# A change to a kernel

A Trainium2 kernel in raw Bass. Each change is traced through the code before it is run; then its result is given, and at the end why.

## The inputs

From the reference program:

~~~python
D_MODEL = 1024
BATCH = 1
SEQ = 1024
DEPTH = 1
N_MIXERS = 3
RMS_EPS = 1e-6
BLOCK = 128
NEG = -1e30
SWA_HEAD_DIM = 64
SWA_HEADS = D_MODEL // SWA_HEAD_DIM
SWA_KV_HEADS = SWA_HEADS // 8
SWA_GROUP = SWA_HEADS // SWA_KV_HEADS
WINDOW = 128
SB_HEAD_DIM = 64
SB_HEADS = D_MODEL // SB_HEAD_DIM
RET_QK_DIM = 256
RET_HEADS = D_MODEL // RET_QK_DIM
RET_V_DIM = 2 * RET_QK_DIM
D_FF = 4 * D_MODEL
N_A = len(range(0, DEPTH, N_MIXERS))
N_B = len(range(1, DEPTH, N_MIXERS))
N_C = len(range(2, DEPTH, N_MIXERS))
DEPTH_2 = 2
GRID_W = 64
CTX_LEN = 256
EPS = 1e-6
A_WIDTH = D_MODEL // 2
A_CONV_W = 31
B_GROUPS = 4
B_WIDTH = D_MODEL // 2
B_GROUP_DIM = B_WIDTH // B_GROUPS
C_WIDTH = D_MODEL // 2
C_CONV_W = 3
HEAD_DIM = 64
N_Q_HEADS = (D_MODEL // 2) // HEAD_DIM
N_KV_HEADS = max(N_Q_HEADS // 4, 1)
Q_GROUP = N_Q_HEADS // N_KV_HEADS
ATT_WIDTH = N_Q_HEADS * HEAD_DIM
KV_WIDTH = N_KV_HEADS * HEAD_DIM
ROPE_BASE = 10000.0
NEG_INF = -1e30
EVEN_MIX = A_WIDTH + B_WIDTH
def setup_inputs(seed=0):
    out = dict(first_inputs(seed))
    for name, value in second_inputs(seed + 1).items():
        if name != "x":
            out[name + "_2"] = value
    return out
def setup_inputs(seed=0):
    import zlib
    import numpy as np
    out = dict(_drawn_inputs(seed))
    spreads = {}
    factors = {'attn_norm': 5.591,
     'mlp_norm': 3.002,
     'final_norm': 2.846,
     'swa_sinks': 10.853,
     'ctx_2': 45.437,
     'c_ctx_2': 2.942,
     'e_norm_2': 8.0,
     'e_b_mod_2': 5.342,
     'e_a_conv_b_2': 8.0,
     'e_a_ln_g_2': 8.0,
     'e_a_ln_b_2': 8.0,
     'e_a_pw_b_2': 8.0,
     'o_norm_2': 7.615,
     'o_b_mod_2': 3.609,
     'o_sink_2': 8.0,
     'final_norm_2': 24.672}
    for name, (base, spread) in spreads.items():
        noise = np.random.default_rng([zlib.crc32(name.encode()), seed]).standard_normal(out[name].shape)
        drawn = base * np.exp(spread * noise) if base else spread * noise
        out[name] = __import__('jax').numpy.asarray(drawn.astype(out[name].dtype))
    for name, factor in factors.items():
        out[name] = (out[name] * factor).astype(out[name].dtype)
    return out
~~~

## The kernel

This version passes the check below. Parts that the changes do not touch are left out, as marked.

~~~python
from contextlib import ExitStack
import concourse.bass as bass
from concourse import mybir
ALU = mybir.AluOpType
ACT = mybir.ActivationFunctionType
F32 = mybir.dt.float32
F32R = mybir.dt.float32r
BF16 = mybir.dt.bfloat16
P = 128
D = 1024
KC = D // P
SEQ = 1024
# ... lines 13 to 59 left out
def build(nc, t):
# ... lines 61 to 69 left out
    with es:
# ... lines 71 to 97 left out
        def load_unit(sp, u):
            if u >= R:
                sp.wait_ge(units_begun, u - R + 2)
            sp.dma_start(raw[:, u % R, :], t["wstream"][u]).then_inc(raw_loaded[u % R], 16)
        def loads(sp, first, last):
            lo = W0[first] + R - 1 if W0[first] else 2
            for u in range(lo, min(W0[last] + dict(STAGES)[last] + R - 1, UNITS)):
                load_unit(sp, u)
        def split_hi(act, u):
            if u < UNITS:
                act.wait_ge(raw_loaded[u % R], (u // R + 1) * 16)
                act.copy(wH[:, u % R, :], raw[:, u % R, :]).then_inc(weights_hi, 1)
        def split_lo(eng, u):
            if u < UNITS:
                eng.wait_ge(weights_hi, u + 1)
                eng.tensor_tensor(wL[:, u % R, :], raw[:, u % R, :], wH[:, u % R, :].bitcast(F32), ALU.subtract)\
                    .then_inc(weights_split, 1)
# ... lines 115 to 164 left out
        class Norm:
# ... lines 166 to 238 left out
            def pe_cols(self, pe, ti, count):
                n = self.tiles[ti][1]
                pe.wait_ge(squares_added, self.squares.added0 + self.squares.FREE + count)
                for b in range(n // P):
                    m = pe.matmul(bank(self.sum_banks[ti])[:, b:b + 1], self.squares.acc[:, ti, b * P:b * P + P],
                                  inv_d[:, 0:1], start=True, stop=True)
                m.then_inc(norm_sems["sq_used"], 1)
            def pe_spread(self, pe, ti):
                n = self.tiles[ti][1]
                self.wait(pe, "diag_ready", ti + 1)
                pe.matmul(bank(self.sum_banks[ti], n), ones[:], self.sq[:, ti, 0:n], start=True, stop=True)\
                    .then_inc(norm_sems["spread" if self.scaled else "rstd_ready"], 1)
# ... lines 251 to 466 left out
        def qkv_sp(sp):
            for part, loaded in enumerate(x_loaded):
# ... lines 469 to 471 left out
                if part == 1:
                    load_unit(sp, 0)
                    load_unit(sp, 1)
            for u in range(2, 8):
                load_unit(sp, u)
# ... lines 477 to 489 left out
        def qkv_act(act):
# ... lines 491 to 498 left out
            split_hi(act, 0)
            split_hi(act, 1)
# ... lines 501 to 504 left out
            split_hi(act, 2)
# ... lines 506 to 521 left out
            for j in range(3, 12):
                high(j)
                split_hi(act, qkv_split(j))
        def qkv_dve(dve):
# ... lines 526 to 528 left out
            split_lo(dve, 0)
# ... lines 530 to 532 left out
            split_lo(dve, 1)
# ... lines 534 to 540 left out
            split_lo(dve, 2)
# ... lines 542 to 567 left out
            for j in range(3, 12):
                low(j)
                split_lo(dve, qkv_split(j))
        def qkv_pe(pe):
            pe.wait_ge(consts_set, 3)
            norm1.pe_cols(pe, 0, KC)
            norm1.pe_spread(pe, 0)
            def between(pe, j, k):
                if (j, k) == (0, COLS1_AT):
                    norm1.pe_cols(pe, 1, 2 * KC)
                if (j, k) == (2, 0):
                    norm1.pe_spread(pe, 1)
# ... lines 580 to 931 left out
        def heads_pe(pe):
# ... lines 933 to 949 left out
            for j, (v, f, ti) in enumerate(WO_TILES):
                u, half = WO_U + v, v // 4
                for k in range(4):
                    if k % 2 == 0:
                        yield wo_piece(j) - 1 + k // 2
                    if (j, k) == (WO_TAIL + 2, 1):
                        norm2.pe_cols(pe, 0, WO_TAIL - 15)
                    if (j, k) == (WO_TAIL + 3, 2):
                        norm2.pe_spread(pe, 0)
# ... lines 959 to 971 left out
        def heads_act(act):
            for c in range(4):
                for ti in range(2):
# ... lines 975 to 977 left out
                    if ti == 0:
                        split_hi(act, 8 + c)
            for j, (v, f, ti) in enumerate(WO_TILES):
# ... lines 981 to 983 left out
                for w in range(8):
                    if j == split_tile(w):
                        split_hi(act, WO_U + w + 2)
# ... lines 987 to 989 left out
        def heads_dve(dve):
            for c in range(4):
# ... lines 992 to 997 left out
                split_lo(dve, 8 + c)
            for j, (v, f, ti) in enumerate(WO_TILES):
# ... lines 1000 to 1004 left out
                for w in range(8):
                    if j == split_tile(w):
                        split_lo(dve, WO_U + w + 2)
# ... lines 1008 to 1026 left out
        def heads_sp(sp):
            for c in range(2):
                yield 8 * c + 1
                load_unit(sp, 8 + c)
            yield 17
            load_unit(sp, WO_U)
            yield 25
            load_unit(sp, WO_U + 1)
# ... lines 1035 to 1037 left out
            for v in range(8):
                yield wo_piece(begin_tile(v)) - 1
                load_unit(sp, WO_U + 2 + v)
# ... lines 1041 to 1147 left out
        def norm4_spread(pe, ti):
            if ti < 2:
                pe.wait_ge(rms_step, 3 * ti + 2)
            norm4.pe_spread(pe, ti)
# ... lines 1152 to 1171 left out
        def mlp_sp(sp):
            for q in range(0, QUARTERS):
                for i in range(0, 4):
                    for s in range(2):
                        load_unit(sp, base + R - 1 + 16 * q + 2 * i + s)
# ... lines 1177 to 1184 left out
                for i in range(0, 4):
                    for s in range(2):
                        load_unit(sp, base + R - 1 + 16 * q + 8 + 2 * i + s)
# ... lines 1188 to 1225 left out
        def mlp_act(act):
# ... lines 1227 to 1229 left out
            split_hi(act, base)
# ... lines 1231 to 1237 left out
            split_hi(act, base + 1)
# ... lines 1239 to 1244 left out
            split_hi(act, base + 2)
# ... lines 1246 to 1258 left out
            for j in range(2, 16):
                hidden_tile(0, j)
                split_hi(act, base + up_split(j))
# ... lines 1262 to 1264 left out
            def hidden(q):
                for j in range(16):
                    hidden_tile(q, j)
                    if j % 2:
                        split_hi(act, base + 2 + 16 * q + j // 2)
            for q in range(0, QUARTERS - 1):
                if q:
                    hidden(q)
                for i in range(0, 4):
                    for s in range(2):
                        split_hi(act, base + 2 + 16 * q + 8 + 2 * i + s)
# ... lines 1276 to 1282 left out
            for j in range(13):
                square(j)
                if down3_split(j):
                    split_hi(act, base + 56 + down3_split(j))
            act.activation(rms_cols[:, 2, 0:1], eps[:, 0:1], ACT.Sqrt)
            square(13)
            split_hi(act, E0)
# ... lines 1290 to 1293 left out
            split_hi(act, E0 + 1)
# ... lines 1295 to 1298 left out
            split_hi(act, E0 + 2)
# ... lines 1300 to 1306 left out
        def mlp_dve(dve):
# ... lines 1308 to 1311 left out
            split_lo(dve, base)
# ... lines 1313 to 1322 left out
            split_lo(dve, base + 1)
# ... lines 1324 to 1330 left out
            split_lo(dve, base + 2)
# ... lines 1332 to 1358 left out
            for j in range(2, 16):
                hidden_tile(0, j)
                split_lo(dve, base + up_split(j))
# ... lines 1362 to 1365 left out
            def hidden(q):
                for j in range(16):
                    hidden_tile(q, j)
                    if j % 2:
                        split_lo(dve, base + 2 + 16 * q + j // 2)
                    if j % 4 == 3:
                        modulations(q, j // 4)
            def down(q):
                for i in range(0, 4):
                    for s in range(2):
# ... lines 1376 to 1380 left out
                        split_lo(dve, base + 2 + 16 * q + 8 + 2 * i + s)
# ... lines 1382 to 1406 left out
            for j in range(14):
                residual(j)
                add(j)
                if down3_split(j):
                    split_lo(dve, base + 56 + down3_split(j))
            split_lo(dve, E0)
# ... lines 1413 to 1423 left out
            split_lo(dve, E0 + 1)
# ... lines 1425 to 1433 left out
            split_lo(dve, E0 + 2)
# ... lines 1435 to 1445 left out
        def mlp_pe(pe):
            pe.sem_inc(up_drained, 4)
            pe.sem_inc(down_drained, 4)
            def between(pe, j, k):
                if (j, k) == (0, 3):
                    norm2.pe_cols(pe, 1, 16)
                if (j, k) == (0, 7):
                    norm2.pe_spread(pe, 1)
# ... lines 1454 to 1508 left out
        def ein_sp(sp):
# ... lines 1510 to 1522 left out
            load_unit(sp, E0 + 2)
# ... lines 1524 to 1527 left out
            for u in range(E0 + 3, E0 + 20 + R - 1):
                load_unit(sp, u)
        def ein_act(act):
# ... lines 1531 to 1542 left out
            for s in range(2):
                split_hi(act, E0 + 3 + s)
            for i in range(1, HALF):
                act.wait_ge(ci_ready, i + 1)
                for s, (dst, func) in enumerate(((sig, ACT.Sigmoid), (val, ACT.Copy))):
                    for ti, (c0, n) in enumerate(TILES2):
                        drain(i, s, ti, dst[:, c0:c0 + n], func)
                    split_hi(act, E0 + 3 + 2 * i + s)
            act.wait_ge(ci_ready, HALF + 1)
            for v in range(4):
# ... lines 1553 to 1556 left out
                split_hi(act, E0 + 11 + v)
# ... lines 1558 to 1575 left out
            for i in range(0, 4):
                for s, buf in enumerate((sig, val)):
# ... lines 1578 to 1580 left out
                    if 2 * i + s < 7:
                        split_hi(act, E0 + 15 + 2 * i + s)
# ... lines 1583 to 1591 left out
        def ein_dve(dve):
# ... lines 1593 to 1632 left out
            for v in range(20):
# ... lines 1634 to 1641 left out
                if v:
                    split_lo(dve, E0 + v + 2)
# ... lines 1644 to 1691 left out
        def four_sp(sp):
# ... lines 1693 to 1696 left out
            for i, g in enumerate(order):
                if i == 2:
                    for u in range(W0["dft"] + 2, W0["pw"] + 2):
                        load_unit(sp, u)
                if i == 6:
                    load_unit(sp, W0["eout"])
                if i == 7:
                    load_unit(sp, W0["eout"] + 1)
# ... lines 1705 to 1797 left out
        def four_act(act):
# ... lines 1799 to 1815 left out
            split_hi(act, W0["dft"] + 2)
# ... lines 1817 to 1820 left out
            for j, (ti, c) in enumerate(jobs):
# ... lines 1822 to 1827 left out
                if j == 5:
                    split_hi(act, W0["dft"] + 3)
            split_hi(act, W0["dft"] + 4)
            split_hi(act, W0["dft"] + 5)
            for j, (b, o, n, g, dst, scale) in enumerate(fjobs):
# ... lines 1833 to 1836 left out
                if j in (3, 7, 15):
                    split_hi(act, W0["fw"] + (3, 7, 15).index(j))
            for j, (yc, gc, bias, ti) in enumerate(mjobs):
                act.wait_ge(mix_v, j + 1)
                act.copy(tile_of(yH, yc, ti), gv[:, j % 3, 0:TILES2[ti][1]]).then_inc(y_hi, 1)
                if j in (14, 20):
                    split_hi(act, W0["eout"] + (14, 20).index(j))
        def four_dve(dve):
# ... lines 1845 to 1854 left out
            split_lo(dve, W0["dft"] + 2)
# ... lines 1856 to 1862 left out
            split_lo(dve, W0["dft"] + 3)
# ... lines 1864 to 1868 left out
            split_lo(dve, W0["dft"] + 4)
            split_lo(dve, W0["dft"] + 5)
            for j, (b, o, n, g, dst, scale) in enumerate(fjobs):
# ... lines 1872 to 1874 left out
                if j in (3, 7, 15):
                    split_lo(dve, W0["fw"] + (3, 7, 15).index(j))
# ... lines 1877 to 1881 left out
            for j, (yc, gc, bias, ti) in enumerate(mjobs):
# ... lines 1883 to 1895 left out
                if j in (15, 21):
                    split_lo(dve, W0["eout"] + (15, 21).index(j))
# ... lines 1898 to 1928 left out
        def eout_act(act):
            for j in range(19):
                eout_square(act, j)
                if eout_split(j):
                    split_hi(act, W0["eout"] + eout_split(j))
            act.activation(rms_cols[:, 2, 0:1], eps[:, 0:1], ACT.Sqrt)
            eout_square(act, 19)
            split_hi(act, W0["oin"])
            norm5.act_root(act, 0)
            eout_square(act, 20)
            norm5.act_high(act, 0)
            norm5.act_high(act, 1)
            eout_square(act, 21)
            for c in range(2, 5):
                norm5.act_high(act, c)
            split_hi(act, W0["oin"] + 1)
            norm5.act_high(act, 5)
            eout_square(act, 22)
            norm5.act_high(act, 6)
            norm5.act_high(act, 7)
            eout_square(act, 23)
        def eout_dve(dve):
            dve.wait_ge(y_lo, len(mjobs))
            eout_squares.start(dve)
            dve.wait_ge(landed, 80 + 32)
            for j in range(20):
                eout_residual(dve, j)
                eout_add(dve, j)
                if eout_split(j):
                    split_lo(dve, W0["eout"] + eout_split(j))
            split_lo(dve, W0["oin"])
            norm5.dve_root(dve, 0)
            eout_residual(dve, 20)
            eout_add(dve, 20)
            norm5.dve_value(dve, 0)
            norm5.dve_value(dve, 1)
            norm5.dve_low(dve, 0)
            eout_residual(dve, 21)
            eout_add(dve, 21)
            norm5.dve_value(dve, 2)
            norm5.dve_value(dve, 3)
            norm5.dve_low(dve, 2)
            norm5.dve_value(dve, 4)
            norm5.dve_value(dve, 5)
            norm5.dve_low(dve, 4)
            split_lo(dve, W0["oin"] + 1)
            eout_residual(dve, 22)
            norm5.dve_value(dve, 6)
            eout_add(dve, 22)
            norm5.dve_value(dve, 7)
            norm5.dve_low(dve, 6)
            eout_residual(dve, 23)
            eout_add(dve, 23)
        def eout_pe(pe):
            pe.wait_ge(mix_v, len(mjobs))
            pe.wait_ge(y_lo, len(mjobs))
            def between(pe, j, k):
                if (j, k) == (20, 4):
                    norm5.pe_cols(pe, 0, 20)
                if (j, k) == (20, 7):
                    norm5.pe_spread(pe, 0)
            run_jobs(pe, W0["eout"], EOUT, TILES2, hl2(yH, yL), lambda j: EOUT[j][0] % 2 * T3 + EOUT[j][1], eout_done, eout_drained,
                     None, 0, between, need=eout_need)
        w2H = [sb("w2H0", [KC, TN], A_B, F32R), *u2H[1:]]
        w2L = [sb("w2L0", [KC, TN], A_B + 16 * KB, F32R), *u2L[1:]]
        qH = sb("qH", [HALF, SEQ], A_U, F32R)
        qL = sb("qL", [HALF, SEQ], A_U + 16 * KB, F32R)
        k2H = sb("k2H", [TOK], A_B + 32 * KB, F32R)
        mask = sb("mask", [3 * P], A_B + 37 * KB)
        zeros = sb("zeros", [2 * P], A_B + 37 * KB + 1536)
        k2L = sb("k2L", [TOK], A_X + 32 * KB, F32R)
        rope = sb("rope", [2, SEQ], A_M)
        rt = sb("rt", [2, TN], A_M + 8 * KB)
        rr = sb("rr", [2, TN], A_M + 12 * KB)
        rv = sb("rv", [2, TN], A_M + 16 * KB)
        v2T = sb("v2T", [TOK], A_M + 20 * KB)
        ag = sb("ag", [SEQ], A_M + 25 * KB)
        O0 = W0["oin"]
        names = ("rope_loaded kv_done k_drained rt_ready rot_done rr_ready rot_v q_hi q_lo q_done kc_hi "
                 "ag_done ag_drained ag_stored cc_done cc_drained cx_done cx_drained cb_done cb_drained cg_done cg_drained "
                 "c_step c_v yc_hi yc_lo rt_used").split()
        S = {v: sem("o_" + v) for v in names}
        norm5 = Norm("norm5", lambda c, ti: tile_of(x, c, ti), TILES2,
                     lambda c, ti: gmod[:, 1, c, vec(ti):vec(ti) + 1],
                     lambda c, ti: modv[:, 24 + c, vec(ti):vec(ti) + 1],
                     lambda part, c, ti: tile_of(w2L if part else w2H, c, ti), A_M, sum_banks=(6, 7, 5),
                     squares=eout_squares, v_at=6 * KB)
        OIN_KV = [(0, 0), (1, 0), (0, 1), (1, 1), (0, 2), (1, 2)]
        def oin_sp(sp):
# ... lines 2018 to 2026 stand in the diff
        def rotate_pe(pe, n0, ti, granted=0):
            j = n0 + ti
            pe.wait_ge(S["rt_ready"], j + 1 + granted)
            pe.wait_ge(S["rr_ready"], j + 1)
            pe.matmul(bank(6 + ti), swap[:], rt[:, ti, :], start=True, stop=True).then_inc(S["rot_done"], 1)
        def oin_pe(pe):
# ... lines 2033 to 2048 stand in the diff
                        rotate_pe(pe, (2 * i + s) * 2, ti, 4)
            pe.wait_ge(S["rt_ready"], 4 + 8)
            pe.sem_inc(S["ag_drained"], 4)
            for n in range(4):
                i, s = divmod(n, 2)
                linear_unit(pe, O0 + 6 + n, 2 * n, KC, TILES1, hl2(w2H, w2L),
                            lambda ti: s * 2 + ti, S["ag_done"], S["ag_drained"])
                if n == 0:
                    for ti in range(2):
                        rotate_pe(pe, 8, ti, 4)
            pe.wait_ge(S["ag_drained"], 12)
            pe.wait_ge(S["rr_ready"], 12)
        def oin_act(act):
            norm5.act_root(act, 1)
# ... lines 2063 to 2068 stand in the diff
                act.wait_ge(done, at)
                if not (isinstance(j, int) and j < 2):
                    act.wait_ge(S["rot_v"], j - 1)
                act.copy(rt[:, ti, :], bank(b)).then_inc(S["rt_ready"], 1)
            def rot_hi(n0, ti, dst):
                act.wait_ge(S["rot_v"], n0 + ti + 1)
                act.copy(dst, rv[:, ti, :]).then_inc(S["q_hi"], 1)
            for ti in range(2):
                rot_in(0, ti, S["kv_done"], 2 * ti + 1, ti)
            act.wait_ge(S["kv_done"], 5)
            act.copy(k2H[:, SEQ:TOK], bank(2, CTX)).then_inc(S["kc_hi"], 1)
# ... lines 2080 to 2087 stand in the diff
                for s in range(2):
                    n0 = 2 + (2 * i + s) * 2
                    for ti in range(2):
                        rot_in(n0, ti, S["q_done"], (2 * i + s) * 2 + ti + 1, s * 2 + ti)
                    split_hi(act, O0 + 4 + 2 * i + s)
                    for ti in range(2):
                        rot_hi(n0, ti, qH[:, bass.ds(2 * i + s, 1), TN * ti:TN * ti + TN].rearrange("p a n -> p (a n)"))
            act.sem_inc(S["ag_stored"], 16)
            for i in range(0, 2):
                for s in range(2):
                    act.wait_ge(S["ag_stored"], (2 * i + s + 1) * 16)
                    for ti in range(2):
                        act.wait_ge(S["ag_done"], (2 * i + s) * 2 + ti + 1)
                        act.activation(ag[:, TN * ti:TN * ti + TN], bank(s * 2 + ti), ACT.Silu).then_inc(S["ag_drained"], 1)
                    act.wait_ge(S["ag_drained"], (2 * i + s) * 2 + 2 + 4)
                    act.dma_start(ag_d[:, bass.ds(2 * i + s, 1), :].rearrange("p a n -> p (a n)"), ag[:])\
                        .then_inc(S["ag_stored"], 16)
                    split_hi(act, O0 + 8 + 2 * i + s)
            act.wait_ge(S["q_lo"], 10)
        def oin_dve(dve):
            dve.memset(zeros[:], 0.0)
            for ti in (1, 2):
                norm5.dve_root(dve, ti)
            for j in range(KC, 3 * KC):
                norm5.dve_value(dve, j)
# ... lines 2113 to 2118 stand in the diff
                j = n0 + ti
                w = slice(TN * ti, TN * ti + TN)
                dve.wait_ge(S["rot_done"], j + 1)
                if not (isinstance(j, int) and j < 2):
                    dve.wait_ge(S["q_lo"], j - 1)
                dve.tensor_tensor(rr[:, ti, :], bank(6 + ti), rope[:, 1, w], ALU.mult).then_inc(S["rr_ready"], 1)
                dve.tensor_tensor(rt[:, ti, :], rt[:, ti, :], rope[:, 0, w], ALU.mult).then_inc(S["rt_used"], 1)
                dve.wait_ge(S["rt_used"], j + 1)
                dve.wait_ge(S["rr_ready"], j + 3)
                dve.tensor_tensor(rv[:, ti, :], rt[:, ti, :], rr[:, ti, :], ALU.add).then_inc(S["rot_v"], 1)
            def rot_lo(n0, ti, H, L):
                dve.wait_ge(S["q_hi"], n0 + ti + 1)
                dve.tensor_tensor(L, rv[:, ti, :], H.bitcast(F32), ALU.subtract).then_inc(S["q_lo"], 1)
# ... lines 2132 to 2138 stand in the diff
            for ti in range(2):
                rot_lo(0, ti, k2H[:, TN * ti:TN * ti + TN], k2L[:, TN * ti:TN * ti + TN])
            for i in range(0, 2):
                for s in range(2):
                    n0 = 2 + (2 * i + s) * 2
                    split_lo(dve, O0 + 4 + 2 * i + s)
                    for ti in range(2):
                        rot(n0, ti)
                    for ti in range(2):
                        H, L = (a[:, bass.ds(2 * i + s, 1), TN * ti:TN * ti + TN].rearrange("p a n -> p (a n)")
                                for a in (qH, qL))
                        rot_lo(n0, ti, H, L)
            for y in range(4):
                split_lo(dve, O0 + 8 + y)
            dve.wait_ge(x_spilled, 48)
            dve.wait_ge(S["q_lo"], 10)
        logits2 = sb("logits2", [3, 4, 640], A_X)
        gate_tile = sb("gate_tile", [2, 2, P], A_X + 30 * KB)
        vz2H = sb("vz2H", [10, 3 * 64], A_M, F32R)
        vz2L = sb("vz2L", [10, 3 * 64], A_M + 7680, F32R)
        prod = sb("prod", [SEQ + 2], A_M + 15 * KB)
        HOLES = (A_U + 64 * KB, A_U + 72 * KB)
        cv = [sb("cv0", [SEQ], A_X + 37 * KB), sb("cv1", [SEQ], A_M + 19 * KB + 32), sb("cv2", [SEQ], A_M + 23 * KB + 32),
              sb("cv3", [SEQ], HOLES[1] + 4 * KB)]
        gated_out = sb("gated_out", [2, P], A_M + 27 * KB + 32)
        other_out = sb("other_out", [2, P], A_M + 28 * KB + 32)
        pT2 = [(sb(f"pT2H{i}", [TN], at, F32R)[:], sb(f"pT2L{i}", [TN], at + 2 * KB, F32R)[:])
               for i, at in enumerate((HOLES[0], HOLES[0] + 4 * KB, HOLES[1]))]
        ycH = sb("ycH", [HALF, SEQ], A_U + 32 * KB, F32R)
        ycL = sb("ycL", [HALF, SEQ], A_U + 48 * KB, F32R)
        xo = sb("xo", [KC, SEQ], A_B)
        BRANCH = ("cc", "cx", "cb", "cg")
        PIECES = KC // 2
        def piece(i, y, ti):
            return ((i * 4 + y) * 2 + ti + 1) * PIECES
        def branch_pe(pe):
            for i in range(HALF):
                for y, v in enumerate(BRANCH):
                    u = O0 + 10 + 4 * i + y
                    for ti, (c0, n) in enumerate(TILES1):
                        for k in range(KC):
                            if k % 2 == 0:
                                yield piece(i, y, ti) - PIECES + k // 2 + 1
                            if k == 0 and ti == 0:
                                pe.wait_ge(weights_split, u + 1)
                            if k == 0 and y:
                                pe.wait_ge(S[BRANCH[y - 1] + "_drained"], 2 * i + ti + 1)
                            elif k == 0 and i:
                                pe.wait_ge(S["cg_drained"], 2 * i - 1 + ti)
                            w = slice(k * P, k * P + P)
                            f, m = mm3(pe, bank(6 + ti), wH[:, u % R, w], wL[:, u % R, w], w2H[ti][:, k, :], w2L[ti][:, k, :], k == 0, k == KC - 1)
                            if ti == 0 and k == 0:
                                f.then_inc(units_begun, 1)
                        m.then_inc(S[v + "_done"], 1)
        def branch_act(act):
            for i in range(HALF):
                for ti in range(2):
                    yield piece(i, 0, ti)
                    act.wait_ge(S["cc_done"], 2 * i + ti + 1)
                    if i:
                        act.wait_ge(S["c_v"], i)
                    act.copy(prod[:, 1 + TN * ti:1 + TN * ti + TN], bank(6 + ti)).then_inc(S["cc_drained"], 1)
                    if ti == 0:
                        split_hi(act, O0 + 12 + 4 * i)
                yield piece(i, 1, 0)
                split_hi(act, O0 + 13 + 4 * i)
                yield piece(i, 2, 0)
                split_hi(act, O0 + 14 + 4 * i)
                for ti in range(2):
                    yield piece(i, 3, ti)
                    act.wait_ge(S["cg_done"], 2 * i + ti + 1)
                    act.wait_ge(S["c_step"], 3 * i + 3)
                    act.activation(prod[:, 1 + TN * ti:1 + TN * ti + TN], bank(6 + ti), ACT.Silu).then_inc(S["cg_drained"], 1)
                    if ti == 0:
                        split_hi(act, O0 + 15 + 4 * i)
            act.wait_ge(S["cg_done"], 2 * HALF)
            for i in range(HALF):
                yield ALL_PIECES + 2 + 2 * i
                act.wait_ge(S["c_v"], i + 1)
                act.copy(ycH[:, i, :], cv[i][:]).then_inc(S["yc_hi"], 1)
        def branch_dve(dve):
# ... lines 2220 to 2222 left out
            for i in range(HALF):
                c = cv[i]
                yield piece(i, 0, 1)
                split_lo(dve, O0 + 12 + 4 * i)
# ... lines 2227 to 2232 left out
                split_lo(dve, O0 + 13 + 4 * i)
# ... lines 2234 to 2250 left out
                split_lo(dve, O0 + 14 + 4 * i)
                yield piece(i, 3, 1) + 1
                split_lo(dve, O0 + 15 + 4 * i)
# ... lines 2254 to 2260 left out
        def branch_sp(sp):
            for c in range(4 * HALF):
                yield 8 * c + 1
                load_unit(sp, O0 + 12 + c)
# ... lines 2265 to 2324 left out
        def oout_dve(dve):
# ... lines 2326 to 2332 left out
            for j in range(14):
                residual(j)
                if oout_split(j):
                    split_lo(dve, W0["oout"] + oout_split(j))
# ... lines 2337 to 2342 left out
        def oout_act(act):
# ... lines 2344 to 2351 left out
            for j in range(13):
                square(j)
                gain(j)
                if oout_split(j):
                    split_hi(act, W0["oout"] + oout_split(j))
# ... lines 2357 to 2366 left out
        def oout_pe(pe):
# ... lines 2368 to 2372 left out
            for n, (j, ks, ends) in enumerate(blocks):
# ... lines 2374 to 2383 left out
                for i, k in enumerate(ks):
                    if (j, i) == (14, 4):
                        norm6.pe_cols(pe, 0, 14)
                    if (j, i) == (15, 0):
                        norm6.pe_spread(pe, 0)
# ... lines 2389 to 2395 left out
            norm6.pe_cols(pe, 1, 16)
            norm6.pe_spread(pe, 1)
# ... lines 2398 to 2547 left out
~~~

## The check

Each version is built for the chip and then run in the instruction-level simulator with its race detector on. The run must end, and the outputs must be finite and agree with the reference within bounds. A version can fail by a data race, a semaphore race, a deadlock, NaN or inf, wrong values, a read of memory that it has not written, or a refusal by the build. The simulator fills memory that was never written with NaN and refuses most reads of bytes that still belong to an earlier tile.

## Change 1, to the kernel above

~~~diff
--- before.py
+++ after.py
@@ -2018,9 +2018,10 @@
             sp.wait_ge(eout_drained, 8 * T3)
             sp.dma_start(x2_d, hx[:]).then_inc(x_spilled, 16)
             sp.dma_start(mask[:], t["mask"]).then_inc(S["rope_loaded"], 16)
+            load_unit(sp, O0 + 2)
             norm5.wait_ready(sp, 3 * KC)
             sp.dma_start(rope[:], t["rope"]).then_inc(S["rope_loaded"], 16)
-            for u in range(O0 + 2, O0 + 12):
+            for u in range(O0 + 3, O0 + 12):
                 load_unit(sp, u)
         def oin_pool(pool):
             norm5.pool(pool)
@@ -2033,16 +2034,19 @@
             pe.sem_inc(S["k_drained"], 6)
             pe.sem_inc(S["rr_ready"], 2)
             def between(pe, j, k):
-                if (j, k) in ((0, 2), (0, 3)):
-                    norm5.pe_cols(pe, k - 1, 24)
-                if (j, k) in ((0, 5), (0, 6)):
-                    norm5.pe_spread(pe, k - 4)
+                if (j, k) in ((0, 5), (0, 7)):
+                    ti = 1 if k == 5 else 2
+                    norm5.pe_cols(pe, ti, 22 + ti)
+                if (j, k) in ((1, 6), (1, 7)):
+                    norm5.pe_spread(pe, k - 5)
             run_jobs(pe, O0, OIN_KV, TILES2, hl2(w2H, w2L), lambda j: OIN_KV[j][0] * T3 + OIN_KV[j][1], S["kv_done"], S["k_drained"],
                      norm5, 2, between, need=lambda j: 0, trail=2)
-            pe.wait_ge(S["k_drained"], 6 + 4)
+            pe.wait_ge(S["rt_ready"], 2)
             pe.sem_inc(S["rt_ready"], 4)
             for i in range(0, 2):
                 for s in range(2):
+                    if i == 0 and s == 1:
+                        pe.wait_ge(S["k_drained"], 6 + 4)
                     linear_unit(pe, O0 + 2 + 2 * i + s, (2 * i + s) * 2, KC, TILES1, hl2(w2H, w2L),
                                 lambda ti: s * 2 + ti, S["q_done"], S["rt_ready"], off=2)
                     for ti in range(2):
@@ -2063,6 +2067,8 @@
             norm5.act_root(act, 2)
             for j in range(KC, 3 * KC):
                 norm5.act_high(act, j)
+                if j == 3 * KC - 3:
+                    split_hi(act, O0 + 2)
             norm5.wait_ready(act, 3 * KC)
             def rot_in(n0, ti, done, at, b):
                 j = n0 + ti
@@ -2080,8 +2086,7 @@
             for ti, (c0, n) in enumerate(TILES2):
                 act.wait_ge(S["kv_done"], 2 * ti + 2)
                 act.copy(v2T[:, c0:c0 + n], bank(3 + ti, n)).then_inc(S["k_drained"], 1)
-            for y in range(2):
-                split_hi(act, O0 + 2 + y)
+            split_hi(act, O0 + 3)
             for ti in range(2):
                 rot_hi(0, ti, k2H[:, TN * ti:TN * ti + TN])
             for i in range(0, 2):
@@ -2113,6 +2118,7 @@
                 if j > KC:
                     norm5.dve_low(dve, j - 1)
             norm5.dve_low(dve, 3 * KC - 1)
+            split_lo(dve, O0 + 2)
             dve.wait_ge(S["rope_loaded"], 32)
             norm5.wait_ready(dve, 3 * KC)
             def rot(n0, ti):
@@ -2132,7 +2138,6 @@
             dve.wait_ge(S["kc_hi"], 1)
             dve.tensor_tensor(k2L[:, SEQ:TOK], bank(2, CTX), k2H[:, SEQ:TOK].bitcast(F32), ALU.subtract)\
                 .then_inc(S["k_drained"], 1)
-            split_lo(dve, O0 + 2)
             split_lo(dve, O0 + 3)
             for ti in range(2):
                 rot(0, ti)
~~~

### Trace

1. The hunks in order.
- `oin_sp`: the load of unit O0+2 moves ahead of `norm5.wait_ready(sp, 3 * KC)` and the rope DMA. It touches `raw`, `raw_loaded` and `units_begun`.
- `oin_pe`, `between`: column sums for ti 1 and 2 move from (0,2),(0,3) to (0,5),(0,7), with counts 23 and 24. The spreads move from (0,5),(0,6) to (1,6),(1,7). They touch banks 7 and 5.
- `oin_pe`, after the KV jobs: the wait `k_drained >= 10` becomes `rt_ready >= 2`. The `k_drained` wait moves to i=0, s=1.
- `oin_act`: `split_hi(O0 + 2)` moves behind `act_high(21)`, and O0+3 stays where it was.
- `oin_dve`: `split_lo(O0 + 2)` moves behind `dve_low(23)`, ahead of the rope wait.

2. R is in an omitted line. `lo = W0[first] + R - 1 if W0[first] else 2`, with 2 as the counterpart of R-1 at W0=0, and lists such as `base + R - 1` beside `split_hi(act, base + 2)`, all fit R=3. So O0+2 uses the slot of O0-1, and its load waits `units_begun >= O0+1`, meaning that O0 has begun. PE matmuls start and complete in program order, so O0-1 has been consumed by then.

3. Can the early load overwrite a live slot? The wait is inside `load_unit` and moved with it. `raw` of O0-1 was read by both splits before PE could use that unit. `split_hi` then waits for `raw_loaded[u % R]` at `(u // R + 1) * 16`, a full DMA count. wH and wL are therefore written only after the load, hence after PE left O0-1. That closes the slot question.

4. Can ACT at j=21 wait for something that itself needs `act_high` 22 or 23? The chain is ACT, the SP load, then `units_begun` for O0. SP ahead of it waits only for `eout_drained` 24, which is met by the end of eout; the spill and mask DMAs do not block. The line of `run_jobs` that increments `units_begun` is left out. The passing eout bounds it: `split_lo(W0["oin"])` stands before `dve_root(0)`, and PE at (20,7) needs the diagonal for `pe_spread(0)`. So the first unit of the last pair must count as begun by about job 20, the third job of its pair if the jobs are paired. The matching point in oin is job 2 at the latest, which needs chunks 8 to 15 only. ACT passed those well before 21, so no cycle appears.

5. Counters: `weights_hi` gets O0+1 in eout, then O0+2, O0+3, O0+4, each in order on ACT. `weights_split` follows the same order on DVE. DVE's `split_lo(O0+2)` waits `weights_hi >= O0+3`, raised after `act_high(21)`. ACT needs DVE values 22 and 23 next, and `dve_value(23)` precedes this wait. No cross wait results. O0+3 waits for O0+1 to have begun, which the KV jobs provide.

6. Is `pe_cols(1, 23)` too early? It reads `squares.acc[:, 1, ...]`. The table EOUT is omitted. `pe_cols(pe, 0, 20)` fixes all ti 0 work in jobs 0 to 19. If EOUT is paired as OIN_KV is, jobs 18 to 23 are (6,0),(7,0),(6,1),(7,1),(6,2),(7,2), and ti 1 ends at count 22. An order (6,1),(6,2),(7,1),(7,2) ends it at 23. Either way 23 suffices; only an order that ended with ti 1 would break it, and nothing printed suggests one. The last add then touches another part of `acc`.

7. Bank 5 for ti 2: eout job 23 would use bank 1*3+2=5. The count is 24, so `eout_residual(23)` has read the bank before `eout_add(23)`. Bank 7 is outside eout banks 0 to 5. The groups open at (0,5), (0,7), (1,6) and (1,7) accumulate in banks 0 and 3, and the inserted starts hit 7 and 5. A `start=True` clears written bits of its own bank only, so no partial sum is disturbed.

8. Can the later spreads starve a job? Jobs 0 and 1 are both ti 0, whose chunks come from eout. Job 2 is the first that needs ti 1, and spread 1 is issued within job 1. The diagonals need both column sums, issued in job 0, followed by the roots. On ACT, `act_high(7)` precedes `eout_square(23)`, so PE reaching (0,7) and waiting for 24 holds nothing that ACT needs. Job 5 reuses bank 5 only after job 4 used all ti 2 chunks, so the reads of the spread are over; that relation is unchanged.

9. Banks at the new wait. KV leaves k in banks 0,1,2 and v in 3,4,5. `linear_unit` O0+2 has s=0 and writes banks 0 and 1. Their readers are `rot_in(0, 0)` and `rot_in(0, 1)`, each `act.copy(rt[:, ti, :], bank(b)).then_inc(S["rt_ready"], 1)`. The semaphore starts without a grant, so 2 means that both copies completed. Is bank 2 or 3 touched before `k_drained`? s=1 writes 2 and 3, and the wait for 10 now stands directly ahead of it: six granted, three ACT copies, one DVE subtraction.

10. `rt_ready` by hand: 2 from ACT, then PE adds 4, giving 6. With `off=2` the waits are presumably 3,4 for n=0 and 5,6 for n=2, all met; for n=4 they are 7,8, met by the q copies into `rt` from banks 0,1. ACT cannot add a third increment before `q_done`, which comes after PE's grant. So the wait for 2 cannot be met by other increments. `rotate_pe` j=0 waits 5 and j=1 waits 6, backed by data already present because the grant follows the 2.

11. Rotations of j=0,1 now may precede `k_drained` 10. They write banks 6 and 7, the old norm banks. The last readers there are value computations for ti 0 and 1, finished before KV jobs 0 to 3 could all end. ACT may still read banks 2 to 5 and DVE bank 2; PE is in 0, 1, 6 and 7, so no bank is shared.

12. Does the moved `k_drained` wait close a cycle? PE waits for ACT copies gated by `kv_done`, and for DVE's k2L step gated by `kc_hi` and the rope load. The rope load waits for norm5 ready, which does not depend on later PE work. DVE then waits for hi of O0+3, whose load needs O0+1 begun, and only afterwards for `rot_done`, raised before PE's wait. Everything advances.

13. Rope writes A_M only after `norm5.wait_ready`, as printed. `rope_loaded` still receives mask plus rope, and DVE waits the full 32.

14. Weighing: the riskiest new access is PE writing banks 0 and 1 while other KV banks are being drained. It is closed by `pe.wait_ge(S["rt_ready"], 2)` with the guard at s=1. Residual risk lies in the omitted EOUT order and the begun count inside `run_jobs`. The forecast is a pass.

Verdict before the run: it passes the check (chance of passing: 88 in 100).

### Result

The version passed the check.

## Why change 1 passed

A near version failed with a semaphore race:

~~~text
SemaphoreRace: Activation (I-2992) increments semaphore 205:o_k_drained from 9 to 10 and is not ordered after PE (I-16670)'s wait for it >= 9, which can be met by DVE (I-6530) (incremented it to 9) and also by this update: on hardware the wait may pass after either.
~~~

From that version to this one:

~~~diff
--- before.py
+++ after.py
@@ -2042,5 +2042,5 @@
             run_jobs(pe, O0, OIN_KV, TILES2, hl2(w2H, w2L), lambda j: OIN_KV[j][0] * T3 + OIN_KV[j][1], S["kv_done"], S["k_drained"],
                      norm5, 2, between, need=lambda j: 0, trail=2)
-            pe.wait_ge(S["k_drained"], 6 + 3)
+            pe.wait_ge(S["rt_ready"], 2)
             pe.sem_inc(S["rt_ready"], 4)
             for i in range(0, 2):
~~~

The weakest place is the entry to the first q unit. `linear_unit` with i=0, s=0 writes banks 0 and 1 while banks 2 to 5 are still being drained. `pe.wait_ge(S["rt_ready"], 2)` guards it. `rt_ready` starts without a grant. Its first two increments are the copies in `rot_in(0, ti, ...)` out of banks 0 and 1. No third copy can come before `q_done`, and PE adds its own 4 only after the wait. So only one set of increments meets the value 2.

The near version waited there for `k_drained` at `6 + 3`. Beyond the grant of 6 come four increments from two engines: three ACT copies of `v2T`, and the DVE subtraction into `k2L` out of bank 2. Nine is a partial count, so any order of the two engines can meet it. The message shows this: DVE raised the semaphore to 9, and Activation's step from 9 to 10 is not ordered after PE's wait. The differing line removes that wait. The remaining wait, `6 + 4` at i=0, s=1, asks for the full count before banks 2 and 3 are written. The rule, that a wait must not be meetable by different increments, comes from the message.

On a chip. No chip run of this version is shown, and a pass in the simulator leaves that open.

The trace in hindsight. Steps 9 and 10 decided it: both copies finish before banks 0 and 1 are rewritten, and no other increment can make `rt_ready` 2. Recounted: 6 + 3 + 1 = 10 for `k_drained`; banks 0 and 1, then 2 and 3; waits 5 and 6 in `rotate_pe` for j = 0 and 1. Steps 2, 4, 6 and 10 rested on left-out lines or a guess: R=3, when a unit counts as begun in `run_jobs`, the order of EOUT, and the `off=2` waits. The pass settles these doubts for the simulator: no cycle arises at `split_hi(act, O0 + 2)`, and the count 23 comes late enough.

To carry over. When a full-count wait is replaced by an earlier one, check whether the new value is a partial count of a semaphore that two engines increment. Prefer a semaphore whose only increments up to that value are the drains of the banks about to be written, and keep the full wait ahead of the remaining banks.
